# A change to a kernel

A Trainium2 kernel in Tile. Each change is traced through the code before it is run; then its result is given, and at the end why.

## The inputs

From the reference program:

~~~python
D_MODEL = 2048
BATCH = 1
SEQ = 256
DEPTH = 1
N_HEADS = 16
QK_NOPE_DIM = 128
QK_ROPE_DIM = 64
QK_HEAD_DIM = QK_NOPE_DIM + QK_ROPE_DIM
V_HEAD_DIM = 128
Q_LORA_RANK = 512
KV_LORA_RANK = 512
MLA_WIDTH = N_HEADS * V_HEAD_DIM
ROPE_THETA = 10000.0
Q_BLOCK = 128
POOL_WINDOWS = (2, 4, 8, 16)
POOL_GROUPS = len(POOL_WINDOWS)
POOL_GROUP_DIM = 256
POOL_WIDTH = POOL_GROUPS * POOL_GROUP_DIM
N_BRANCHES = 2
RMS_EPS = 1e-6
LN_EPS = 1e-5
DEEPNORM_ALPHA = (2.0 * DEPTH) ** 0.25
DEEPNORM_BETA = (8.0 * DEPTH) ** -0.25
IN_SPLITS = (Q_LORA_RANK, KV_LORA_RANK + QK_ROPE_DIM, MLA_WIDTH, POOL_WIDTH, POOL_WIDTH, N_BRANCHES * D_MODEL)
IN_WIDTH = sum(IN_SPLITS)
IN_OFFSETS = tuple(sum(IN_SPLITS[:i + 1]) for i in range(len(IN_SPLITS) - 1))
kernel_name = 'hybrid_mla_pool_gated_deepnorm_adaln'
_drawn_inputs = setup_inputs
def setup_inputs(seed: int = 0) -> dict:
    key = jax.random.key(seed)
    ks = jax.random.split(key, 18)
    L, D = DEPTH, D_MODEL
    def nrm(k, shape, scale):
        return jax.random.normal(k, shape, jnp.float32) * scale
    return {
        'x': nrm(ks[0], (BATCH, SEQ, D), 1.0),
        'c': nrm(ks[1], (BATCH, D), 1.0),
        'positions': jnp.broadcast_to(jnp.arange(SEQ, dtype=jnp.int32), (BATCH, SEQ)),
        'w_ada': nrm(ks[2], (L, D, 3 * D), 0.1 * D ** -0.5),
        'b_ada': nrm(ks[3], (L, 3 * D), 0.01),
        'w_in': nrm(ks[4], (L, D, IN_WIDTH), D ** -0.5),
        'b_gates': nrm(ks[5], (L, N_BRANCHES * D), 0.01),
        'q_norm_g': 1.0 + nrm(ks[6], (L, Q_LORA_RANK), 0.01),
        'w_q_b': nrm(ks[7], (L, Q_LORA_RANK, N_HEADS * QK_HEAD_DIM), Q_LORA_RANK ** -0.5),
        'kv_norm_g': 1.0 + nrm(ks[8], (L, KV_LORA_RANK), 0.01),
        'w_kv_b': nrm(ks[9], (L, KV_LORA_RANK, N_HEADS * (QK_NOPE_DIM + V_HEAD_DIM)), KV_LORA_RANK ** -0.5),
        'w_mla_o': nrm(ks[10], (L, MLA_WIDTH, D), DEEPNORM_BETA * MLA_WIDTH ** -0.5),
        'w_pool_g': nrm(ks[11], (L, POOL_GROUPS, POOL_GROUP_DIM, POOL_GROUP_DIM), POOL_GROUP_DIM ** -0.5),
        'pool_scale': 1.0 + nrm(ks[12], (L, POOL_WIDTH), 0.02),
        'w_pool_o': nrm(ks[13], (L, POOL_WIDTH, D), DEEPNORM_BETA * POOL_WIDTH ** -0.5),
        'w_out': nrm(ks[14], (L, D, D), DEEPNORM_BETA * D ** -0.5),
        'ln_g': 1.0 + nrm(ks[15], (L, D), 0.01),
        'ln_b': nrm(ks[16], (L, D), 0.01),
    }
def setup_inputs(seed=0):
    import zlib
    import numpy as np
    out = dict(_drawn_inputs(seed))
    spreads = {}
    factors = {'c': 4.658,
     'w_ada': 4.42,
     'b_ada': 8.0,
     'b_gates': 21.408,
     'q_norm_g': 30.789,
     'w_q_b': 3.822,
     'kv_norm_g': 35.675,
     'pool_scale': 82.17,
     'ln_g': 158.225,
     'ln_b': 171.247}
    for name, (base, spread) in spreads.items():
        noise = np.random.default_rng([zlib.crc32(name.encode()), seed]).standard_normal(out[name].shape)
        drawn = base * np.exp(spread * noise) if base else spread * noise
        out[name] = __import__('jax').numpy.asarray(drawn.astype(out[name].dtype))
    for name, factor in factors.items():
        out[name] = (out[name] * factor).astype(out[name].dtype)
    return out
~~~

## The kernel

This version passes the check below. Parts that the changes do not touch are left out, as marked.

~~~python
import math
from contextlib import ExitStack
import concourse.bass as bass
import concourse.tile as tile
from concourse import mybir
from concourse.masks import make_identity
from concourse._compat import with_exitstack
F32 = mybir.dt.float32
F32R = mybir.dt.float32r
I32 = mybir.dt.int32
AF = mybir.ActivationFunctionType
ALU = mybir.AluOpType
P = 128
D = 2048
S = 256
KT = D // P
H = 16
DN = 128
DR = 64
DQ = DN + DR
DV = 128
RANK = 512
RK = RANK // P
POOL_WINDOWS = (2, 4, 8, 16)
PAD = 16
RMS_EPS = 1e-6
LN_EPS = 1e-5
ALPHA = 2.0 ** 0.25
UNIT = 2048
HALF = UNIT // 2
RAWB = 5
HB = 4
NCHUNK = 27
NW = 8
TAIL = 20
TAIL_STEPS = ((2, 0), (3, 1))
TC = 1536
SPIN = (54, 26, 8, 10, 8, 2, 2)
ROWS = (3, 7, 11, 15)
WQ = 6
WA = (0.05, 0.0, 0.0, 0.0)
WB = (0.85, 0.85, 0.85, 0.8)
N0, N1, P0, P1, M0, M1 = 0.13, 0.5, 0.35, 0.8, 0.84, 0.92
NEG = -3.0e38
ROPE = 0.04
NPO = (2, 2, 2, 2, 2, 2, 2, 0)
ORD = ((0, 0), (1, 1), (2, 2), (3, 3))
CB = 512
GA = ((0, 0.1, 0.7),)
GM = ((1, 0.05, 0.5), (2, 0.55, 0.9))
GO = ((3, 0.05, 0.7),)
OFF_QKV = 0
OFF_KPE = 1024
OFF_MG = 1088
OFF_PI = 3136
OFF_PG = 4160
OFF_G = 5184
def seeds(name, cb, k0):
    return k0 > 2 or k0 == 2 and cb % 2 == 1
KGROUPS = ((0, 2), (2, 3), (5, 5), (10, 6))
ADA = (((2, 3),), ((5, 3), (8, 2)), ((10, 2), (12, 4)))
@with_exitstack
def hybrid_layer(
    ctx: ExitStack,
    tc: tile.TileContext,
    x, c, positions, w_ada, b_ada, w_in, b_gates, q_norm_g, w_q_b, kv_norm_g, w_kv_b,
    w_mla_o, w_pool_g, pool_scale, w_pool_o, w_out, ln_g, ln_b, rope_const,
    out,
):
    nc = tc.nc
    V, A, T, G = nc.vector, nc.scalar, nc.tensor, nc.gpsimd
    x, out = x[0], out[0]
    w_ada, w_in = w_ada[0], w_in[0]
    w_q_b, w_kv_b, w_mla_o = w_q_b[0], w_kv_b[0], w_mla_o[0]
    w_pool_g, w_pool_o, w_out = w_pool_g[0], w_pool_o[0], w_out[0]
    const = ctx.enter_context(tc.tile_pool(name="const", bufs=1))
    stage = ctx.enter_context(tc.tile_pool(name="stage", bufs=2))
    chunk = ctx.enter_context(tc.tile_pool(name="chunk", bufs=NCHUNK))
    work = ctx.enter_context(tc.tile_pool(name="work", bufs=2))
    psum = ctx.enter_context(tc.tile_pool(name="psum", bufs=4, space=bass.MemoryType.PSUM))
    psum2 = ctx.enter_context(tc.tile_pool(name="psum2", bufs=4, space=bass.MemoryType.PSUM))
    def bank():
        return psum.tile([P, 512], F32, tag="ps", name="ps")
    def sums():
        return psum2.tile([P, 512], F32, tag="ps2", name="ps2")
    def wk(n, name, dt=F32):
        return work.tile([P, 512], dt, tag="W", name=name, bufs=NW)[:, :n]
    def ck(dt=F32, shape=(P, 4, S), name="ck"):
        return chunk.tile(list(shape), dt, tag="C", name=name)
    def split(src, hi, lo):
        A.activation(hi, src, AF.Copy)
        V.tensor_tensor(lo, src, hi.bitcast(F32), op=ALU.subtract)
    def mm3(ps, wh, wl, xh, xl, first, last):
        T.matmul(ps, lhsT=wh, rhs=xh, start=first, stop=False, skip_group_check=True)
        T.matmul(ps, lhsT=wh, rhs=xl, start=False, stop=False, skip_group_check=True)
        T.matmul(ps, lhsT=wl, rhs=xh, start=False, stop=last, skip_group_check=True)
    def mm3t(ps, xh, xl, wh, wl, first, last):
        T.matmul(ps, lhsT=xh, rhs=wh, start=first, stop=False, skip_group_check=True)
        T.matmul(ps, lhsT=xl, rhs=wh, start=False, stop=False, skip_group_check=True)
        T.matmul(ps, lhsT=xh, rhs=wl, start=False, stop=last, skip_group_check=True)
    class Raw:
        def __init__(self, pieces, parts):
            self.pieces, self.left, self.tile = pieces, parts, None
        def fetch(self):
            self.tile = stage.tile([P, UNIT], F32, tag="raw", name="raw", bufs=RAWB)
            for dst, src in self.pieces(self.tile):
                nc.sync.dma_start(dst, src)
    class Job:
        def __init__(self, fn, raw=None, view=None, pool=None, stacked=False):
            self.fn, self.raw, self.view, self.pool, self.pair = fn, raw, view, pool, None
            self.stacked, self.barrier = stacked, False
        def convert(self):
            src = self.view(self.raw.tile)
            n = math.prod(src.shape[1:])
            if self.pool == "C":
                hi, lo = [ck(F32R, shape=(P, HALF), name=n) for n in ("wh", "wl")]
            else:
                hi, lo = [stage.tile([P, HALF], F32R, tag=n, name=n, bufs=HB) for n in ("hi", "lo")]
            if self.stacked:
                w = hi[:, :2 * n].rearrange("p (a h b) -> p a h b", a=src.shape[1], h=2)
                split(src, w[:, :, 0, :], w[:, :, 1, :])
                self.pair = (w.rearrange("p a h b -> p a (h b)"),)
            else:
                hi, lo = [w[:, :n].rearrange("p (a b) -> p a b", a=src.shape[1]) for w in (hi, lo)]
                split(src, hi, lo)
                self.pair = (hi, lo)
    def execute(jobs):
        events = []
        nxt, held = 0, 0
        for i, jb in enumerate(jobs):
            while nxt < len(jobs):
                j = jobs[nxt]
                if j.barrier and nxt > i:
                    break
                if j.view is None:
                    if j.raw is not None:
                        events.append((1, nxt))
                    nxt += 1
                    continue
                if j.pool is None:
                    if held >= HB:
                        break
                    held += 1
                events.append((0, nxt))
                nxt += 1
            if jb.raw is None or jb.view is not None:
                events.append((1, i))
            if jb.view is not None and jb.pool is None:
                held -= 1
        order, seen = [], set()
        for kind, i in events:
            r = jobs[i].raw
            if r is not None and id(r) not in seen:
                seen.add(id(r))
                order.append(r)
        f, live = 0, 0
        for kind, i in events:
            jb = jobs[i]
            while f < len(order) and live < RAWB:
                order[f].fetch()
                f += 1
                live += 1
            if kind == 0:
                jb.convert()
            else:
                jb.fn(*(jb.pair or ((jb.raw.tile,) if jb.raw is not None and jb.view is None else ())))
                jb.pair = None
            if jb.raw is not None and (kind == 0 or jb.view is None):
                jb.raw.left -= 1
                if jb.raw.left == 0:
                    live -= 1
    def weave(main, *others):
        res = []
        n = len(main)
        marks = []
        for lst, a, b in others:
            for q, jb in enumerate(lst):
                marks.append((n * (a + (b - a) * (q + 1) / len(lst)), len(marks), jb))
        marks.sort(key=lambda m: m[:2])
        q = 0
        for i, jb in enumerate(main):
            res.append(jb)
            while q < len(marks) and marks[q][0] <= i + 1:
                res.append(marks[q][2])
                q += 1
        return res + [m[2] for m in marks[q:]]
    def todo(*fns):
        return [Job(f) for f in fns]
    def kview(src):
        return src.rearrange("(k p) n -> p k n", p=P)
    def block(src, nk, cols, fns, axis):
        n = nk * cols
        raw = Raw(lambda t: [(t[:, :n].rearrange("p (k n) -> p k n", k=nk), src)], len(fns))
        jobs = []
        for i, fn in enumerate(fns):
            def view(t, i=i):
                v = t[:, :n].rearrange("p (k n) -> p k n", k=nk)
                if axis == "c":
                    w = cols // len(fns)
                    return v[:, :, i * w:(i + 1) * w]
                w = nk // len(fns)
                return v[:, i * w:(i + 1) * w, :]
            jobs.append(Job(fn, raw, view))
        return jobs
    def tok_jobs(wv, col, k0, nk, stat, done, seeded=None, shared=None):
        banks = []
        def fn(wh, wl, k):
            if k == k0:
                banks.extend(seeded or (sums(), sums()))
            n = wh.shape[1]
            for t in range(2):
                for i in range(n):
                    xh, xl = stat(k + i)
                    ts = slice(t * P, (t + 1) * P)
                    mm3t(banks[t], xh[:, ts], xl[:, ts], wh[:, i, :], wl[:, i, :], seeded is None and k + i == k0, k + i == k0 + nk - 1)
            if k + n == k0 + nk:
                done(banks)
        if shared:
            raw, i = shared
            return [Job(
                lambda wh, wl: fn(wh, wl, k0), raw,
                lambda t: t.rearrange("p (k n) -> p k n", k=nk)[:, :, i * CB:(i + 1) * CB],
            )]
        jobs = []
        for ka in range(k0, k0 + nk, UNIT // CB):
            n = min(UNIT // CB, k0 + nk - ka)
            cuts = list(range(0, n, 2)) + [n]
            raw = Raw(
                lambda t, ka=ka, n=n: [
                    (t[:, :n * CB].rearrange("p (k n) -> p k n", k=n), wv[:, ka:ka + n, col:col + CB]),
                ], len(cuts) - 1,
            )
            for a, b in zip(cuts, cuts[1:]):
                def view(t, a=a, b=b):
                    return t[:, a * CB:b * CB].rearrange("p (k n) -> p k n", n=CB)
                jobs.append(Job(lambda wh, wl, k=ka + a: fn(wh, wl, k), raw, view))
        return jobs
    def turn(src, done):
        for b in range(2):
            pt = bank()
            for a in range(2):
                for t in range(2):
                    T.transpose(
                        pt[:, a * S + t * P:a * S + (t + 1) * P], src[:, t, (2 * b + a) * P:(2 * b + a + 1) * P], ident,
                    )
            done(b, pt.rearrange("p (a n) -> p a n", a=2))
    c_sb = const.tile([P, KT], F32, name="c_sb")
    nc.sync.dma_start(c_sb, c[0].rearrange("(p t) -> p t", t=KT))
    xt = []
    for t in range(2):
        for j in range(2):
            xx = ck(shape=(P, HALF), name="x0")
            nc.sync.dma_start(xx, x[t * P:(t + 1) * P, j * HALF:(j + 1) * HALF])
            xt.append(xx)
    s_c = const.tile([P, KT], F32, name="s_c")
    A.activation(s_c, c_sb, AF.Silu)
    ident = const.tile([P, P], F32, name="ident")
    make_identity(nc, ident)
    ones = const.tile([P, P], F32, name="ones")
    V.memset(ones, 1.0)
    ones_r = const.tile([P, P], F32R, name="ones_r")
    A.copy(ones_r, ones)
    vecs = const.tile([P, P], F32, name="vecs")
    V.memset(vecs, 0.0)
    vT = const.tile([P, 48], F32, name="vT")
    VB_ADA, VB_PS, VB_Q, VB_KV = 0, 32, 40, 44
    def load_vecs():
        for o, n, src in (
            (VB_ADA, 32, b_ada[0, 0:2 * D]), (VB_PS, 8, pool_scale[0]),
            (VB_Q, 4, q_norm_g[0]), (VB_KV, 4, kv_norm_g[0]),
        ):
            nc.scalar.dma_start(vecs[o:o + n, :], src.rearrange("(r q) -> r q", q=P))
    mask = const.tile([P, 3, P], F32, name="mask")
    rcount = const.tile([P, 4, PAD], F32, name="rcount")
    def late_consts():
        G.memset(mask, 0.0)
        for j in (0, 2):
            G.affine_select(
                out=mask[:, j, :], in_=mask[:, j, :], pattern=[[-1, P]], compare_op=ALU.is_ge,
                fill=NEG, base=0, channel_multiplier=1,
            )
        for g, w in enumerate(POOL_WINDOWS):
            G.memset(rcount[:, g, :], 1.0 / w)
            for t in range(min(w - 1, PAD)):
                G.memset(rcount[:, g, t:t + 1], 1.0 / (t + 1))
    w_ada_v = w_ada.rearrange("(p t) e -> p t e", t=KT)
    mod_shift = const.tile([P, KT], F32, name="mod_shift")
    mod_scale = const.tile([P, KT], F32, name="mod_scale")
    nT, hh, hl = [], [], []
    def accumulate(acc, src, t, first):
        if first:
            V.tensor_scalar(acc, src, s_c[:, t:t + 1], None, op0=ALU.mult)
        else:
            V.scalar_tensor_tensor(acc, src, s_c[:, t:t + 1], acc, op0=ALU.mult, op1=ALU.add)
    def accumulate_raw(acc, raw, per, ui):
        w = acc.shape[1]
        for i in range(per):
            accumulate(acc, raw[:, i * w:(i + 1) * w], ui * per + i, ui == i == 0)
    def modulation(pa, k0, nk):
        V.tensor_tensor(
            mod_shift[:, k0:k0 + nk], pa[:, 0:nk], vT[:, VB_ADA + k0:VB_ADA + k0 + nk], op=ALU.add,
        )
        V.scalar_tensor_tensor(
            mod_scale[:, k0:k0 + nk], pa[:, nk:2 * nk], 1.0,
            vT[:, VB_ADA + KT + k0:VB_ADA + KT + k0 + nk], op0=ALU.add, op1=ALU.add,
        )
    def fold(pa, acc, first, last):
        n = acc.shape[1] // P
        for j in range(n):
            T.matmul(
                pa[:, j:j + 1], lhsT=acc[:, j * P:(j + 1) * P], rhs=ones[:, 0:1], start=first and j == 0,
                stop=last, skip_group_check=True,
            )
    def ada_jobs(k0, nk):
        ncol = nk * P
        per = UNIT // (2 * ncol)
        nu = KT // per
        accs = []
        def unit(raw, ui):
            if ui == 0:
                accs.append((ck(shape=(P, 1024), name="acc") if nk > 2 else wk(512, "acc"))[:, :2 * ncol])
            accumulate_raw(accs[0], raw, per, ui)
        def pieces(t, ui):
            rv = t[:, :per * 2 * ncol].rearrange("p (t s n) -> p t s n", t=per, s=2)
            return [
                (rv[:, :, i, :], w_ada_v[:, ui * per:(ui + 1) * per, i * D + k0 * P:i * D + (k0 + nk) * P])
                for i in range(2)
            ]
# ... lines 329 to 347 left out
    def rstd_steps(dst, var, eps, ve, t):
        def a(between=lambda: None):
            V.tensor_scalar(ve, var, eps, None, op0=ALU.add)
            A.activation(t, ve, AF.Sqrt)
            between()
            V.reciprocal(dst, t)
        def b():
            if dst.shape[1] == 1:
                V.scalar_tensor_tensor(t, dst, dst, ve, op0=ALU.mult, op1=ALU.mult)
            else:
                V.tensor_tensor(t, dst, dst, op=ALU.mult)
                V.tensor_tensor(t, t, ve, op=ALU.mult)
            V.tensor_scalar(t, t, -0.5, 1.5, op0=ALU.mult, op1=ALU.add)
            V.tensor_tensor(dst, dst, t, op=ALU.mult)
        return a, b
    def ln_stats(stats):
        mv = work.tile([P, 8], F32, tag="mv", name="mv")
        V.bn_aggr(mv[:, 0:2], stats.rearrange("p a b -> p (a b)"))
        for f in rstd_steps(mv[:, 2:3], mv[:, 1:2], LN_EPS, mv[:, 3:4], mv[:, 4:5]):
            f()
        return mv[:, 0:1], mv[:, 2:3]
    def normalize(t, a, b, scale_bias, eng=A):
        rs, nmr = scale_bias
        xx = xt[2 * t + a // HALF][:, a % HALF:a % HALF + b - a]
        if eng is A:
            A.activation(xx, xx, AF.Identity, scale=rs, bias=nmr)
        else:
            V.tensor_scalar(xx, xx, rs, nmr, op0=ALU.mult, op1=ALU.add)
    def to_features(q):
        nT.append(ck(name="nT"))
        for t in range(2):
            pt = bank()
            for j in range(4):
                k = q * 4 + j
                T.transpose(
                    pt[:, j * P:(j + 1) * P], xt[2 * t + k // 8][:, (k % 8) * P:(k % 8 + 1) * P], ident,
                )
            A.copy(nT[q][:, :, t * P:(t + 1) * P], pt.rearrange("p (j n) -> p j n", j=4))
    def hsl(tiles, k):
        return tiles[k // 4][:, k % 4, :]
    tok = {n: [None] * c for n, c in (("qkv", 2), ("pi", 2), ("pg", 2), ("gp", 4), ("mg", 4), ("gm", 4))}
    OFFS = {"qkv": OFF_QKV, "pi": OFF_PI, "pg": OFF_PG, "gp": OFF_G + D, "mg": OFF_MG, "gm": OFF_G}
    w_in_v = kview(w_in)
    pi = []
    def win_tok_jobs(name, cb, k0, nk, first, last):
        seeded = [] if seeds(name, cb, k0) else None
        def seed():
            for t in range(2):
                seeded.append(sums())
                A.copy(seeded[t], tok[name][cb][:, t, :])
        def done(banks):
            if first:
                tok[name][cb] = ck(shape=(P, 2, CB), name=name)
            dst = tok[name][cb]
            for t in range(2):
# ... lines 403 to 420 left out
        def bias():
            b = wk(CB, "bias")
            o = (D if name == "gp" else 0) + cb * CB
            nc.gpsimd.dma_start(b, b_gates[0:1, o:o + CB].broadcast_to([P, CB]))
            biases[name, cb] = b
# ... lines 426 to 439 left out
    def chain(blocks):
        res = []
        for jobs, seed in blocks:
            if seed:
                at = max(len(res) - 1, 0)
                res[at:at] = todo(seed)
            res += jobs
        return res
    biases, pair_raw = {}, {}
    def way_in():
        def w_load(cb):
            w = ck(shape=(P, 2, CB), name="w")
            c0 = OFFS["qkv"] + cb * CB
            nc.sync.dma_start(w, w_in_v[:, 0:2, c0:c0 + CB])
            return w
        def ada_load(i):
            r = ck(shape=(P, 2, 2, 2 * P), name="wa")
            for s in range(2):
                nc.sync.dma_start(r[:, :, s, :], w_ada_v[:, 2 * i:2 * i + 2, s * D:s * D + 2 * P])
            return r
        def direct(t, first):
            for j in range(4):
                T.matmul(
                    pa[:, j:j + 1], lhsT=r[t // 2][:, t % 2, j // 2, (j % 2) * P:(j % 2 + 1) * P], rhs=s_c[:, t:t + 1],
                    start=first and j == 0, stop=False, skip_group_check=True,
                )
        def collect(t):
            accumulate(acc, r[t // 2][:, t % 2].rearrange("p s n -> p (s n)"), t, t == own[0])
        def apply(k):
            h = wk(S, "h")
            a = A.activation(
                hsl(hh, k), hsl(nT, k), AF.Identity, scale=mod_scale[:, k:k + 1], bias=mod_shift[:, k:k + 1],
            )
            V.tensor_scalar(h, hsl(nT, k), mod_scale[:, k:k + 1], mod_shift[:, k:k + 1], op0=ALU.mult, op1=ALU.add)
            return a, V.tensor_tensor(hsl(hl, k), h, hsl(hh, k).bitcast(F32), op=ALU.subtract)
        def spin(n):
            b = bank()
            for _ in range(n):
                T.transpose(b[:, :P], ident, ident)
# ... lines 479 to 483 left out
        bn = [work.tile([P, 4, 6], F32, tag="bns", name="bns") for _ in range(2)]
# ... lines 485 to 487 left out
        def more(n):
            for _ in range(min(n, len(left))):
                collect(left.pop(0))
        def roots():
            m = work.tile([P, 7, 2], F32, tag="mv2", name="mv2", bufs=1)
# ... lines 493 to 518 left out
        w_hi, w_lo = zip(*[[stage.tile([P, HALF], F32R, tag=n, name=n, bufs=HB) for n in ("hi", "lo")] for _ in w])
# ... lines 520 to 530 left out
        def low(cb):
            V.tensor_tensor(w_lo[cb], w[cb].rearrange("p k n -> p (k n)"), w_hi[cb].bitcast(F32), op=ALU.subtract)
# ... lines 533 to 547 left out
        for cb in range(2):
            for q in range(3):
                for k in range(2):
                    x_, w_ = (hsl(hl if q == 1 else hh, k), (w_lo if q == 2 else w_hi)[cb][:, k * CB:(k + 1) * CB])
                    for t in range(2):
# ... lines 553 to 555 left out
                        )
            tok["qkv"][cb] = ck(shape=(P, 2, CB), name="qkv")
            for t in range(2):
                A.copy(tok["qkv"][cb][:, t, :], banks[2 * cb + t])
        return last
    kpe = const.tile([P, 2, S], F32R, name="kpe")
    cos_t = const.tile([P, S], F32, name="cos_t")
    sin_t = const.tile([P, S], F32, name="sin_t")
    rc = const.tile([P, 2], F32, name="rc")
    rt = {}
    def rope_load():
        nc.sync.dma_start(rc, rope_const)
        rt["pos"] = wk(S, "pos", I32)
        nc.sync.dma_start(rt["pos"], positions[0:1, :].broadcast_to([P, S]))
    def parts3(v):
        res = []
        for _ in range(2):
            m, e = math.frexp(v)
            q = math.ldexp(math.floor(m * 2 ** 11), e - 11)
            res.append(q)
            v -= q
        res.append(v)
        return res
# ... lines 579 to 597 left out
    def rope(dst, ps, n):
        sw = wk(S, "sw")
        for b in range(n // 64):
            for o in (0, 32):
                A.copy(sw[b * 64 + o:b * 64 + o + 32, :], ps[b * 64 + 32 - o:b * 64 + 64 - o, :])
        V.tensor_tensor(sw[:n], sw[:n], sin_t[:n], op=ALU.mult)
        V.tensor_tensor(dst, ps[:n], cos_t[:n], op=ALU.mult)
        V.tensor_tensor(dst, dst, sw[:n], op=ALU.add)
    def kpe_jobs():
# ... lines 607 to 622 left out
        n = KT * DR
        raw = Raw(lambda t: [
            (t[:, :n].rearrange("p (k n) -> p k n", k=KT), w_in_v[:, :, OFF_KPE:OFF_KPE + DR])
        ], 2)
        def view(t, q):
            return t[:, q * n // 2:(q + 1) * n // 2].rearrange("p (k n) -> p k n", n=DR)
        return [
            Job(lambda a, q=q: fn(a, q), raw, lambda t, q=q: view(t, q), stacked=True) for q in range(2)
        ]
    cn_h, cn_l = [], []
    nm = {}
    def norm_jobs():
        def sq(i):
            if i == 0:
                nm["r"] = work.tile([P, 4, 4], F32, tag="nr", name="nr", bufs=1)
            for t in range(2):
                junk = wk(CB, "sq")
                A.activation(junk, tok["qkv"][i][:, t, :], AF.Square, accum_out=nm["r"][:, 0, 2 * i + t:2 * i + t + 1])
        def rs(i):
            r = nm["r"]
            if i == 0:
                V.tensor_scalar(r[:, 0, :], r[:, 0, :], 1.0 / RANK, None, op0=ALU.mult)
            rstd_steps(r[:, 1, :], r[:, 0, :], RMS_EPS, r[:, 2, :], r[:, 3, :])[i]()
        def scale_(i):
            for t in range(2):
                q = tok["qkv"][i][:, t, :]
                A.activation(q, q, AF.Copy, scale=nm["r"][:, 1, 2 * i + t:2 * i + t + 1])
        def out(i):
            cn_h.append(ck(F32R, name="cn_h"))
            cn_l.append(ck(F32R, name="cn_l"))
            vb = (VB_Q, VB_KV)[i]
            turn(tok["qkv"][i], scaled(cn_h[i], cn_l[i], vb))
# ... lines 655 to 658 left out
    def scaled(h, l, vb):
        def done(b, ps):
            for a in range(2):
                f = 2 * b + a
                sc = vT[:, vb + f:vb + f + 1]
                A.activation(h[:, f, :], ps[:, a, :], AF.Copy, scale=sc)
                V.scalar_tensor_tensor(
                    l[:, f, :], ps[:, a, :], sc, h[:, f, :].bitcast(F32), op0=ALU.mult, op1=ALU.subtract,
                )
        return done
    def pi_turn(i):
        pi.append(ck(name="pi"))
        turn(tok["pi"][i], lambda b, ps: A.copy(pi[i][:, 2 * b:2 * b + 2, :], ps))
# ... lines 672 to 674 left out
        def window(g, i):
            ug = pi[g // 2][:, 2 * (g % 2):2 * (g % 2) + 2, :]
            src = pst["src"] if i else ug
            sh = 1 << i
            nx = wk(512, "win").rearrange("p (a n) -> p a n", a=2)
            V.tensor_tensor(nx[:, :, sh:], src[:, :, sh:], src[:, :, :S - sh], op=ALU.add)
            V.tensor_copy(nx[:, :, :sh], src[:, :, :sh])
            pst["src"] = nx
# ... lines 683 to 695 left out
        def parts():
            pl_h.append(ck(F32R, name="pl_h"))
            pl_l.append(ck(F32R, name="pl_l"))
            split(pst["pl"], pl_h[-1], pl_l[-1])
# ... lines 700 to 724 left out
    def zp_turn(i):
        zp_h.append(ck(F32R, name="zp_h"))
        zp_l.append(ck(F32R, name="zp_l"))
        turn(tok["pg"][i], scaled(zp_h[i], zp_l[i], VB_PS + 4 * i))
    w_pool_o_v, w_mla_o_v, w_out_v = kview(w_pool_o), kview(w_mla_o), kview(w_out)
    def pool_out(cb):
        def done(banks):
            dst = tok["gp"][cb]
            for t in range(2):
                V.tensor_tensor(dst[:, t, :], banks[t], dst[:, t, :], op=ALU.mult)
        return tok_jobs(
            w_pool_o_v, cb * CB, 0, 8, lambda k: (zp_h[k // 4][:, k % 4, :], zp_l[k // 4][:, k % 4, :]), done,
        )
# ... lines 738 to 741 left out
    def latent_jobs(p, cur):
        def feats(wh, wl, i, name):
            ps = sums()
            for a in range(2):
                for k in range(RK):
                    o = 2 * k + a
                    mm3(ps[:, a * S:(a + 1) * S], wh[:, o, :], wl[:, o, :], cn_h[i][:, k, :], cn_l[i][:, k, :],
                        k == 0, k == RK - 1)
            cur[name] = ck(F32R, shape=(P, 2, 2, S), name=name)
            split(ps.rearrange("p (a n) -> p a n", a=2), cur[name][:, 0], cur[name][:, 1])
        def q_rope(wh, wl):
            ps = sums()
            for k in range(RK):
                w = [v[:, 2 * k:2 * k + 2, :].rearrange("p a b -> p (a b)") for v in (wh, wl)]
                mm3(ps[:, :S], w[0], w[1], cn_h[0][:, k, :], cn_l[0][:, k, :], k == 0, k == RK - 1)
            f = wk(S, "qf")
            rope(f, ps[:, :S], P)
            cur["qp"] = wk(512, "qp", F32R).rearrange("p (a n) -> p a n", a=2)
            for a in range(2):
                r, o = slice(64 * a, 64 * a + 64), slice(64 - 64 * a, 128 - 64 * a)
                A.copy(cur["qp"][r, a, :], f[r, :])
                V.tensor_tensor(cur["qp"][o, a, :], f[r, :], cur["qp"][r, a, :].bitcast(F32), op=ALU.subtract)
        def values(wh, wl):
            if p % 2 == 0:
                vals[p // 2] = ck(shape=(P, 2, 4, DV), name="vn")
            vn, h0 = vals[p // 2], 2 * (p % 2)
            ps = sums()
            for t in range(2):
                o = ps[:, t * 256:(t + 1) * 256]
                for k in range(RK):
                    w = [v[:, 2 * k:2 * k + 2, :].rearrange("p a b -> p (a b)") for v in (wh, wl)]
                    xh = cn_h[1][:, k, t * P:(t + 1) * P]
                    xl = cn_l[1][:, k, t * P:(t + 1) * P]
                    T.matmul(o, lhsT=xh, rhs=w[0], start=k == 0, stop=False, skip_group_check=True)
                    T.matmul(o, lhsT=xh, rhs=w[1], start=False, stop=False, skip_group_check=True)
                    T.matmul(o, lhsT=xl, rhs=w[0], start=False, stop=k == RK - 1, skip_group_check=True)
            A.copy(vn[:, :, h0:h0 + 2, :], ps.rearrange("p (t h d) -> p t h d", t=2, h=2))
        jobs = []
        hd = 2 * p
        for wv, w, cuts, fns in (
            (w_q_v, DQ, (0, DN, DQ), (lambda a, b: feats(a, b, 0, "qn"), q_rope)),
            (w_kv_v, DN + DV, (0, DN, DN + DV), (lambda a, b: feats(a, b, 1, "kn"), values)),
        ):
            n = RK * 2 * w
            raw = Raw(
                lambda t, wv=wv, w=w, n=n: [
                    (t[:, :n].rearrange("p (k n) -> p k n", k=RK), wv[:, :, hd * w:(hd + 2) * w]),
                ], 2,
            )
            for i in range(2):
                def view(t, n=n, w=w, c0=cuts[i], c1=cuts[i + 1]):
                    return t[:, :n].rearrange("p (g d) -> p g d", d=w)[:, :, c0:c1]
                jobs.append(Job(fns[i], raw, view))
        return jobs
    pairs = [{} for _ in range(H // 2)]
    probs, ys = {}, {}
    m2 = mask.rearrange("p a n -> p (a n)")
    tiles = ((0, slice(0, P)), (1, slice(P, 3 * P)))
    def scores(i):
        d, a = pairs[i // 2], i % 2
        qn, kn, qp = d["qn"], d["kn"], d["qp"][:, a, :]
        ps = bank()
        p1, p0 = ps[:, :S], ps[:, S:].rearrange("p (h n) -> p h n", h=2)
        for n, (x_, y_) in enumerate(((0, 0), (0, 1), (1, 0))):
            T.matmul(p1, lhsT=qn[:, x_, a, P:], rhs=kn[:, y_, a, :], start=n == 0, stop=False, skip_group_check=True)
        for y_ in range(2):
            T.matmul(p1, lhsT=qp[:, P:], rhs=kpe[:, y_, :], start=False, stop=y_ == 1, skip_group_check=True)
        for x_ in range(2):
            T.matmul(p0, lhsT=qn[:, x_, a, :P], rhs=kn[:, :, a, :P], start=x_ == 0, stop=False, skip_group_check=True)
        T.matmul(p0, lhsT=qp[:, :P], rhs=kpe[:, :, :P], start=False, stop=True, skip_group_check=True)
        sb = wk(3 * P, "sb")
        st = work.tile([P, 4], F32, tag="st", name="st", bufs=4)
        V.tensor_tensor(sb[:, :P], p0[:, 1, :], m2[:, :P], op=ALU.add)
        for t, sl in tiles:
            V.tensor_tensor_reduce(
                out=sb[:, sl], in0=p1 if t else p0[:, 0, :], in1=m2[:, sl] if t else sb[:, sl],
                scale=-scale, scalar=3.0e38, op0=ALU.add, op1=ALU.min, accum_out=st[:, t:t + 1],
            )
            A.activation(
                sb[:, sl], sb[:, sl], AF.Exp, bias=st[:, t:t + 1], scale=-1.0, accum_out=st[:, 2 + t:3 + t],
            )
        probs[i] = sb, st
    def transp(i):
        sb, st = probs[i]
        V.reciprocal(st[:, 2:4], st[:, 2:4])
        pt = bank()
        for j in range(3):
            T.transpose(pt[:, j * P:(j + 1) * P], sb[:, j * P:(j + 1) * P], ident)
        pT = wk(3 * P, "pT")
        A.copy(pT, pt[:, :3 * P])
        probs[i] = pT, st
    def values(i):
        pT, st = probs.pop(i)
        qt, a = i // 4, i % 2
        if a == 0:
            ys[0] = bank()
        py, vn = ys[0].rearrange("p (a t n) -> p a t n", a=2, t=2), vals[qt]
        for t in range(2):
            for j in range(t + 1):
                T.matmul(
                    py[:, a, t, :], lhsT=pT[:, (t + j) * P:(t + j + 1) * P], rhs=vn[:, j, i % 4, :],
                    start=j == 0, stop=j == t, skip_group_check=True,
                )
        cs = slice((i % 4) * P, (i % 4 + 1) * P)
        for t in range(2):
            z = tok["mg"][qt][:, t, cs]
            V.scalar_tensor_tensor(z, py[:, a, t, :], st[:, 2 + t:3 + t], z, op0=ALU.mult, op1=ALU.mult)
    def z_turn(i):
        if i % 4 != 3:
            return
        qt = i // 4
        z_h.append(ck(F32R, name="zh"))
        z_l.append(ck(F32R, name="zl"))
        def done(b, ps):
            sl = slice(2 * b, 2 * b + 2)
            split(ps, z_h[qt][:, sl, :], z_l[qt][:, sl, :])
        turn(tok["mg"][qt], done)
    g1 = []
    def gate_jobs(cb):
        accs = []
        def unit(raw, ui):
            if ui == 0:
                accs.extend((wk(512, "acc"), wk(512, "brow")[0:1]))
                nc.sync.dma_start(accs[1], b_ada[0:1, 2 * D + cb * 512:2 * D + (cb + 1) * 512])
            accumulate_raw(accs[0], raw, 4, ui)
        def parts():
            V.tensor_tensor(accs[0][0:1], accs[0][0:1], accs[1], op=ALU.add)
            src = accs[0]
            accs[:] = [wk(512, name, F32R) for name in ("acch", "accl")]
            split(src, *accs)
        def finish():
            if cb % 2 == 0:
                g1.append(ck(shape=(P, 2, 512), name="g1"))
            ps = bank()
            T.matmul(ps, lhsT=ones_r, rhs=accs[0], start=True, stop=False)
            T.matmul(ps, lhsT=ones_r, rhs=accs[1], start=False, stop=True)
            A.activation(g1[cb // 2][:, cb % 2, :], ps, AF.Identity, bias=ones[:, 0:1])
        cs = slice(2 * D + cb * 512, 2 * D + (cb + 1) * 512)
        return [
            Job(
                lambda r, ui=ui: unit(r, ui),
                Raw(lambda t, ui=ui: [
                    (t.rearrange("p (t n) -> p t n", t=4), w_ada_v[:, ui * 4:(ui + 1) * 4, cs]),
                ], 1),
            ) for ui in range(4)
        ] + todo(parts, finish)
    mh, ml = [], []
    def mla_out(cb):
        def done(banks):
            m = tok["gm"][cb]
            for t in range(2):
                V.tensor_tensor(m[:, t, :], banks[t], m[:, t, :], op=ALU.mult)
                V.tensor_tensor(m[:, t, :], m[:, t, :], tok["gp"][cb][:, t, :], op=ALU.add)
        return tok_jobs(
            w_mla_o_v, cb * CB, 0, KT, lambda k: (z_h[k // 4][:, k % 4, :], z_l[k // 4][:, k % 4, :]), done,
        )
    def m_turn(cb):
        mh.append(ck(F32R, name="mh"))
        ml.append(ck(F32R, name="ml"))
        def done(b, ps):
            sl = slice(2 * b, 2 * b + 2)
            split(ps, mh[cb][:, sl, :], ml[cb][:, sl, :])
        turn(tok["gm"][cb], done)
    fin = {}
    nrow = const.tile([P, 6], F32R, name="nrow")
    V.tensor_scalar(nrow, ones[:, 0:6], 0.0, None, op0=ALU.mult)
    for i in (1, 5):
        V.tensor_copy(nrow[:, i:i + 1], ones[:, 0:1])
    pick = const.tile([6, 2], F32, name="pick")
    V.tensor_tensor(pick[:, 0:1], ident[:6, 4:5], ident[:6, 5:6], op=ALU.add)
    V.tensor_scalar(pick[:, 1:2], pick[:, 0:1], -2.0, 1.0, op0=ALU.mult, op1=ALU.add)
    def final_loads():
        fin["u"] = [[ck(shape=(P, 2, 512), name="ua") for _ in range(2)] for _ in range(2)]
        fin["g"] = [ck(shape=(P, 2, 512), name="lg") for _ in range(2)]
        fin["b"] = [ck(shape=(P, 2, 512), name="lb") for _ in range(2)]
        fin["s"] = [work.tile([P, 4 + t, 6], F32, tag=f"fs{t}", name=f"fs{t}", bufs=1) for t in range(2)]
        for j in range(2):
            cs = slice(j * 1024, (j + 1) * 1024)
            for t in range(2):
                nc.sync.dma_start(fin["u"][t][j].rearrange("p a n -> p (a n)"), x[t * P:(t + 1) * P, cs])
            nc.sync.dma_start(fin["g"][j].rearrange("p a n -> p (a n)"), ln_g[0:1, cs].broadcast_to([P, 1024]))
            nc.sync.dma_start(fin["b"][j].rearrange("p a n -> p (a n)"), ln_b[0:1, cs].broadcast_to([P, 1024]))
    def residual(t, cb, ps, c0=0, c1=512, si=None):
        n = c1 - c0
        tmp = wk(n, "tmp")
        V.tensor_tensor(tmp, ps[:, :n], g1[cb // 2][:, cb % 2, c0:c1], op=ALU.mult)
        uc = fin["u"][t][cb // 2][:, cb % 2, c0:c1]
        V.scalar_tensor_tensor(uc, uc, ALPHA, tmp, op0=ALU.mult, op1=ALU.add)
        V.bn_stats(fin["s"][t][:, cb if si is None else si, :], uc)
    def part(name, t, j, c0=0, c1=512):
        w = fin[name][t][j // 2] if name == "u" else fin[name][j // 2]
        return w[:, j % 2, c0:c1]
    def centre(t, j, mu, c0=0, c1=512):
        u = part("u", t, j, c0, c1)
        V.scalar_tensor_tensor(u, u, mu, part("g", t, j, c0, c1), op0=ALU.subtract, op1=ALU.mult)
    def put(t, j, c0=0, c1=512, eng=nc.sync):
        eng.dma_start(out[t * P:(t + 1) * P, j * 512 + c0:j * 512 + c1], part("u", t, j, c0, c1))
    def close(t, j, rs, c0=0, c1=512):
        u = part("u", t, j, c0, c1)
        V.scalar_tensor_tensor(u, u, rs, part("b", t, j, c0, c1), op0=ALU.mult, op1=ALU.add)
        put(t, j, c0, c1)
    def closing_norm_0():
        mu, rs = ln_stats(fin["s"][0])
        for j in range(4):
            centre(0, j, mu)
        for j in range(4):
            close(0, j, rs)
    def rows_load():
        fin["r"] = stage.tile([P, UNIT], F32, tag="raw", name="rows", bufs=RAWB)[:6, :TC]
        for i in range(6):
            nc.sync.dma_start(fin["r"][i:i + 1], (ln_g, ln_b)[i % 2][0:1, :TC])
    def rows_split():
        rh, fin["rw"] = [
            stage.tile([P, UNIT], F32R, tag="raw", name=n, bufs=RAWB)[:6, :TC] for n in ("rowh", "roww")
        ]
        A.activation(rh, fin["r"], AF.Copy)
        G.tensor_scalar(rh.bitcast(F32), rh.bitcast(F32), pick[:, 1:2], None, op0=ALU.mult)
        G.tensor_scalar(fin["r"], fin["r"], pick[:, 0:1], None, op0=ALU.mult)
        G.tensor_tensor(fin["rw"], fin["r"], rh.bitcast(F32), op=ALU.add)
        v = ck(F32R, shape=(P, 2, 512), name="v")
        fin["v"] = v[:, 0, :], v[:, 1, :]
        split(part("u", 1, 0), *fin["v"])
    def closing_norm_1():
        mv = work.tile([P, 8], F32, tag="mv", name="mv")
        mu, ve, rs, t, nmr = mv[:, 0:1], mv[:, 3:4], mv[:, 2:3], mv[:, 4:5], mv[:, 5:6]
        banks = [bank() for _ in range(4)]
        dg, st = wk(2 * P, "dg", F32R), wk(P, "st", F32R)[:6]
        for _ in range(TAIL):
            T.transpose(banks[3][:, :P], ident, ident)
        V.bn_aggr(mv[:, 0:2], fin["s"][1].rearrange("p a b -> p (a b)"))
        a, b = rstd_steps(rs, mv[:, 1:2], LN_EPS, ve, t)
        a()
        b()
        A.activation(dg[:, :P], ident, AF.Copy, scale=rs)
        V.tensor_scalar(nmr, mu, rs, -1.0, op0=ALU.mult, op1=ALU.mult)
        A.copy(nrow[:, 0:1], nmr)
        A.copy(nrow[:, 4:5], nmr)
        V.scalar_tensor_tensor(dg[:, P:], ident, rs, dg[:, :P].bitcast(F32), op0=ALU.mult, op1=ALU.subtract)
        V.tensor_tensor(nrow[:, 2:3], nmr, nrow[:, 0:1].bitcast(F32), op=ALU.subtract)
        def outer(j):
            cs = slice(j * 512, (j + 1) * 512)
            T.matmul(banks[j], lhsT=st, rhs=fin["rw"][:, cs], start=j > 0, stop=True, skip_group_check=True)
        for i, (d, v) in enumerate(((0, 0), (0, 1), (1, 0))):
            T.matmul(
                banks[0], lhsT=dg[:, d * P:(d + 1) * P], rhs=fin["v"][v], start=i == 0, stop=False,
                skip_group_check=True,
            )
            if i == 1:
                T.transpose(banks[3][:6, :P], nrow.bitcast(F32), ident)
        A.copy(st, banks[3][:6, :P])
        outer(2)
        outer(1)
        outer(0)
        centre(1, 3, mu)
        close(1, 3, rs)
        for j, c0, c1 in ((2, 0, 512), (1, 0, 384), (1, 384, 512)):
            u = part("u", 1, j, c0, c1)
            V.scalar_tensor_tensor(u, u, rs, banks[j][:, c0:c1], op0=ALU.mult, op1=ALU.add)
            put(1, j, c0, c1)
        A.copy(part("u", 1, 0), banks[0])
        put(1, 0, eng=nc.scalar)
    def out_mm(ps, t, kc, k0, wh, wl, first, last):
        for k in range(2):
            xh = mh[kc][:, k0 + k, t * P:(t + 1) * P]
            xl = ml[kc][:, k0 + k, t * P:(t + 1) * P]
            T.matmul(ps, lhsT=xh, rhs=wh[:, k, :], start=first and k == 0, stop=False)
            T.matmul(ps, lhsT=xh, rhs=wl[:, k, :], start=False, stop=False)
            T.matmul(ps, lhsT=xl, rhs=wh[:, k, :], start=False, stop=last and k == 1)
    def out_jobs(cb):
        banks = {}
        keep = []
        def fn(wh, wl, kc, kh):
            if kc == 0 and kh == 0:
                banks[0] = bank()
                if cb < 3:
                    banks[1] = bank()
            first, last = kc == 0 and kh == 0, kc == 3 and kh == 1
            if cb == 3 and (kc, kh) in TAIL_STEPS:
                (rows_load, rows_split)[TAIL_STEPS.index((kc, kh))]()
            out_mm(banks[0], 0, kc, 2 * kh, wh, wl, first, last)
            if cb < 3:
                out_mm(banks[1], 1, kc, 2 * kh, wh, wl, first, last)
            else:
                keep.append((kc, kh, wh, wl, first, last))
            if last:
                if cb < 3:
                    residual(0, cb, banks[0])
                    residual(1, cb, banks[1])
                    u = part("u", 1, cb)
                    V.tensor_tensor(u, u, part("g", 1, cb), op=ALU.mult)
                else:
                    with tc.manual_schedule(engines={getattr(mybir.EngineType, e) for e in ("PE", "DVE", "Activation")}):
                        residual(0, cb, banks[0])
                        closing_norm_0()
                        for q in range(2):
                            c0, c1 = 256 * q, 256 * q + 256
                            ps = bank()
                            for kc, kh, wh, wl, first, last in keep:
                                out_mm(ps[:, :256], 1, kc, 2 * kh, wh[:, :, c0:c1], wl[:, :, c0:c1], first, last)
                            residual(1, cb, ps, c0, c1, 3 + q)
                        closing_norm_1()
        jobs = []
        for kc in range(4):
            jobs += block(
                w_out_v[:, kc * 4:(kc + 1) * 4, cb * 512:(cb + 1) * 512], 4, 512,
                [lambda a, b, q=q, kc=kc: fn(a, b, kc, q) for q in range(2)], "k",
            )
        if cb == 3:
            for jb in jobs[:4]:
                jb.pool = "C"
        return jobs
    J = []
    with tc.manual_schedule(engines={getattr(mybir.EngineType, e) for e in ("PE", "DVE", "Activation", "SP")}):
        behind = way_in()
    J += todo(late_consts)
    for gi, g in enumerate(KGROUPS):
        main = chain([
            win_tok_jobs(n, cb, *g, gi == 0, gi == 3)
            for n in tok for cb in range(len(tok[n])) if gi or n != "qkv"
        ])
        if gi == 0:
            main[4:4] = todo(lambda: after.close())
        if gi == 1:
            main[1:1] = todo(rope_load)
        if gi < 3:
            J += weave(main, ([j for a in ADA[gi] for j in ada_jobs(*a)], WA[gi], WB[gi]))
        else:
            J += weave(main, (todo(rope_tables), 0.0, ROPE), (norm_jobs(), N0, N1), (kpe_jobs(), 0.55, 0.56), (pool_jobs(), P0, P1), (mix_jobs(), M0, M1))
    po = [j for cb in range(4) for j in pool_out(cb)]
    mo = [mla_out(cb) for cb in range(4)]
    J += latent_jobs(0, pairs[0])
    stages = ((scores, 0), (transp, 2), (values, 3), (z_turn, 5))
    last = max(d for _, d in stages)
    att = []
    for p in range(H // 2):
        npo = NPO[p]
        if p < H // 2 - 1:
            fill = weave(latent_jobs(p + 1, pairs[p + 1]), (po[:npo], 0.0, 1.0))
            po = po[npo:]
        else:
            fill = po + mo[0][:6]
            mo[0] = mo[0][6:]
        steps = []
        for i in range(2 * p, 2 * p + 2 if p < H // 2 - 1 else H + last):
            for f, d in stages:
                if 0 <= i - d < H:
                    steps.append(Job(lambda f=f, i=i - d: f(i)))
        att += weave(fill, (steps, 0.0, 1.0))
    def gates(lst):
        res = []
        for cb, a, b in lst:
            gj = gate_jobs(cb)
            res += [(gj[:-1], a, b - 0.02), (gj[-1:], b, b + 0.01)]
        return res
    J += weave(att, *gates(GA))
    for cb in range(1, 4):
        mo[cb][2:2] = todo(lambda cb=cb: m_turn(cb - 1))
    J += weave([j for m in mo for j in m], *gates(GM))
    oj = [out_jobs(cb) for cb in range(4)]
    oj[0][2:2] = todo(lambda: m_turn(3))
    J += weave([j for m in oj for j in m], (todo(final_loads), 0.0, 0.1), *gates(GO))
    after = ExitStack()
    for i in behind:
        after.enter_context(tc.issue_after(i.ins))
    execute(J)
_INS = ['x', 'c', 'positions', 'w_ada', 'b_ada', 'w_in', 'b_gates', 'q_norm_g', 'w_q_b', 'kv_norm_g', 'w_kv_b',
        'w_mla_o', 'w_pool_g', 'pool_scale', 'w_pool_o', 'w_out', 'ln_g', 'ln_b']
_OUTS = [((1, 256, 2048), 'float32')]
def _rope_const():
    import numpy as np
    f = (10000.0 ** (-np.arange(0, DR, 2, dtype=np.float64) / DR)).astype(np.float32)
    inv = np.tile(f, 4)
    sign = np.tile(np.repeat(np.array([-1.0, 1.0], np.float32), 32), 2)
    return np.ascontiguousarray(np.stack([inv, sign], axis=1))
def kernel(**inputs):
    import numpy as _np
    import concourse.bacc as _bacc
    import concourse.tile as _tile
    from concourse import mybir as _mybir
    from concourse.bass_utils import run_bass_kernel_spmd as _run
    nc = _bacc.Bacc("TRN2", target_bir_lowering=False, num_devices=1)
    arrays, args = {}, []
    feeds = [(name, _np.ascontiguousarray(inputs[name])) for name in _INS] + [("rope_const", _rope_const())]
    for name, a in feeds:
        arrays[f"in_{name}_dram"] = a
        args.append(nc.dram_tensor(f"in_{name}_dram", a.shape, _mybir.dt.from_np(a.dtype), kind="ExternalInput").ap())
    for i, (shape, dtype) in enumerate(_OUTS):
        dt = _mybir.dt.from_np(_np.dtype(dtype))
        args.append(nc.dram_tensor(f"out_{i}_dram", shape, dt, kind="ExternalOutput").ap())
    with _tile.TileContext(nc, schedule_with_timeline_sim=True) as tc:
        hybrid_layer(tc, *args)
    r = _run(nc, [arrays], core_ids=[0])
    return r.results[0]["out_0_dram"]
~~~

## The check

Each version is built for the chip and then run in the instruction-level simulator with its race detector on. The run must end, and the outputs must be finite and agree with the reference within bounds. A version can fail by a data race, a semaphore race, a deadlock, NaN or inf, wrong values, a read of memory that it has not written, or a refusal by the build. The simulator fills memory that was never written with NaN and refuses most reads of bytes that still belong to an earlier tile. Tile gives a tile its slot at its first write; tiles of one tag take their slots in the order in which the code first writes them, while other ready work may be reordered; a deadlock over slots is found when the kernel is built.

## Change 1, to the kernel above

~~~diff
--- before.py
+++ after.py
@@ -28,8 +28,8 @@
 ALPHA = 2.0 ** 0.25
 UNIT = 2048
 HALF = UNIT // 2
-RAWB = 5
-HB = 4
+RAWB = 6
+HB = 3
 NCHUNK = 27
 NW = 8
 TAIL = 20
~~~

### Trace

1. The diff has one hunk with two edits.
 - `RAWB = 5` to `6`: the slot count of tag `raw` (`stage`, [P, 2048] F32) and the `live < RAWB` limit in `execute`. The tag also holds `rows`, `rowh` and `roww`.
 - `HB = 4` to `3`: the slot counts of tags `hi` and `lo` (`stage`, [P, 1024] F32R) and the `held >= HB` limit in `execute`. `way_in` also allocates from these tags.
 - No PSUM bank, shape or index changes.

2. Space. A raw slot is 2048*4 = 8192 bytes per partition, so `raw` goes from 40960 to 49152. A hi slot plus a lo slot is 2*4096 = 8192, so the pair of tags goes from 32768 to 24576. The sum is 73728 bytes both before and after. SBUF use does not grow.

3. `RAWB` in `execute`. `while f < len(order) and live < RAWB: order[f].fetch()` keeps at most six raws live, and `raw.left` falls at the last convert or direct use. Six slots match six live raws. Prefetch reaches one raw further, and nothing indexes a raw by slot.

4. The rows tiles. `rows_load` runs at (kc, kh) = (2, 0) of cb 3 and `rows_split` at (3, 1). They need three raw slots outside the `live` count. The last weights are kc 2 and kc 3 of cb 3; their raws are read only by `convert`. Is a slot short? Six slots leave more room than five, and no raw fetch is left to follow `rowh` and `roww`. Closed.

5. `HB` in `way_in`. `w_hi, w_lo = zip(*[... for _ in w])` takes one pair per entry of `w`. The printed readers index `[cb]` with cb in 0, 1. How `w` is built is left out; two entries would fit three slots.

6. `HB` in `execute`, ordinary jobs. Each convert does `held += 1`, and each fn of such a job does `held -= 1`. With a limit of three, the converts of jobs 0, 1, 2 come first, then fn 0, convert 3, fn 1, and so on. At `held == 3` the held jobs have indices from i upward, so job i is already converted before its fn. For a job whose fn is the last reader of its pair, three slots suffice with less lookahead.

7. Is the fn always the last reader? In `out_jobs(3)` it is not: `keep.append((kc, kh, wh, wl, first, last))` stores the pair, and the last fn reads all of them in `for kc, kh, wh, wl, first, last in keep`. There are 4 kc times 2 q = 8 jobs. `for jb in jobs[:4]: jb.pool = "C"` sends the first four to chunk. Jobs 4, 5, 6 and 7 use `hi` and `lo`, and all four pairs must live until job 7's fn. The old `HB = 4` is exactly that number.

8. By hand with three slots: converts of jobs 4, 5, 6 occupy all three `hi` slots and all three `lo` slots. Job 4's fn appends its pair, `held` falls to 2, and `execute` emits job 7's convert. The limit counts job 4 as finished, but its pair is still to be read. The first write of job 7's `hi` needs a slot from job 4, 5 or 6.

9. Can a slot be freed in time? A tile is released after all its accessors. For job 4 those include the t = 1 matmuls on columns 0:256 (q = 0) and 256:512 (q = 1). Jobs 5 and 6 have the same late readers.

10. Could PE perform those reads ahead of job 7's? The loop lies inside `tc.manual_schedule(engines=...)` with PE named, so its code order is kept. Within q = 0 it runs jobs 0 to 7; only then comes q = 1 with job 4's columns 256:512. The q = 0 step of job 7 reads `wh` of job 7, which needs job 7's convert.

11. The circle: convert of job 7 waits for a slot of job 4, 5 or 6; each release waits for its q = 1 matmul; that matmul follows q = 0 job 7 on PE; that one waits for convert of job 7. `lo` has the same circle. No raw slot or DMA order breaks it. Since the release waits for the late reads, old bytes are not overwritten, so wrong values or a stale read do not come first.

12. Weighing: the space total is unchanged, and the ordinary converts and the raw ring hold. The cycle over `hi`/`lo` slots in the last output block needs four live pairs against three slots and does not depend on timing. The forecast is a deadlock over slots, found when the kernel is built.

Verdict before the run: it deadlocks (chance of passing: 3 in 100).

### Result

The version deadlocked.

~~~text
DeadlockException: Deadlock detected!
Tile hi_7159 (needed by I-7161, InstActivation from kernel.py::91) is waiting for a slot of tag 'hi' (without tag= or offset=, a tile's tag is its name) of pool 'stage' (bufs=3); all of that tag's slots are held by hi_7067, hi_7088, hi_7117.
If the tiles on a line above must be live at the same time, raise bufs= for their tag or give some of them another tag.
  line 1131, in kernel: with _tile.TileContext(nc, schedule_with_timeline_sim=True) as tc:
~~~

## Trying a fix

Steps 7 to 11 found this fault: `hi_7159` is the pair of job 7, and `hi_7067`, `hi_7088`, `hi_7117` are those of jobs 4, 5 and 6. `HB = 3` set it off. One pair must live elsewhere; chunk is full at 27, while tag `raw` has room.

~~~diff
--- before.py
+++ after.py
@@ -115,4 +115,7 @@
             if self.pool == "C":
                 hi, lo = [ck(F32R, shape=(P, HALF), name=n) for n in ("wh", "wl")]
+            elif self.pool == "R":
+                both = stage.tile([P, UNIT], F32R, tag="raw", name="both", bufs=RAWB)
+                hi, lo = both[:, :HALF], both[:, HALF:]
             else:
                 hi, lo = [stage.tile([P, HALF], F32R, tag=n, name=n, bufs=HB) for n in ("hi", "lo")]
@@ -1050,4 +1053,5 @@
             for jb in jobs[:4]:
                 jb.pool = "C"
+            jobs[4].pool = "R"
         return jobs
     J = []
~~~

Jobs 5, 6 and 7 now fill three `hi` and three `lo` slots. Job 4's halves fill one raw tile, first written after the last raw is fetched. Even kc 2, kc 3, `both`, `rows`, `rowh` and `roww` together make six. Chunk stays at 27 (8 `mh`/`ml`, 2 `g1`, 8 `fin`, 8 weights, 1 `v`), and no space is added. The remaining risk is the earlier conversion of job 4 and order in left-out code. Chance of passing: 88 in 100.

The patched version passed the check.

The run confirms that the build no longer deadlocks and that the outputs pass; the patched version was not run on a chip. The patch cures the fault: all four pairs stay live, with `RAWB = 6` and `HB = 3` kept. It gives up one raw slot in the last block and leaves job 4 outside the `held` limit. Matching the three holders to jobs 4, 5 and 6 is inferred from the code. Whether five raw slots would suffice was not tried.

## Why change 1 failed

A slot of a tag is free only when its tile is released, and the release waits for every reader in the code. The counter `held` in `execute` neither takes nor frees a slot; it only orders the emission and assumes that a job's `fn` is the last reader of its pair. `out_jobs(3)` breaks that assumption through `keep`. Before the change these lines were protected only because `HB = 4` equalled the number of jobs left after `jobs[:4]`.

On a chip. The build stops while the instructions are being ordered, so no program exists and nothing reaches a chip.

The trace in hindsight. The forecast was right. Steps 7 and 8 decided it, and steps 9 to 11 close the circle.

Step 3 is inexact: `raw.left` falls at every convert or direct use, and it is `live` that falls when `raw.left` reaches zero.

Step 5 rested on left-out lines of `way_in`. The patched version passed with three slots per tag, so they suffice there. The same circle over `lo` is likely, but the message names only `hi`. The raw ring of steps 3 and 4 passed with six slots, in the patched version that also places one weight pair in it.

To carry over. When a change lowers `bufs` of a tag, count the tiles that later code still reads through saved references such as `keep`, not only those that the issue counter regards as held.
